# A change to a kernel

A Trainium2 kernel in raw Bass. Each change is traced through the code before it is run; then its result is given, and at the end why.

## The inputs

From the reference program:

~~~python
D_MODEL = 1024
BATCH = 1
SEQ = 128
DEPTH = 2
DEC_BATCH = 1
DEC_SEQ = 512
PAST_LEN = 128
GRID_W = 64
MIX_WIDTH = D_MODEL
CONV_CH = D_MODEL // 4
HYENA_CH = D_MODEL // 4
FOURIER_CH = D_MODEL // 4
HEAD_DIM = 64
N_Q_HEADS = (D_MODEL // 4) // HEAD_DIM
N_KV_HEADS = N_Q_HEADS // 2
Q_PER_KV = N_Q_HEADS // N_KV_HEADS
ATT_CH = N_Q_HEADS * HEAD_DIM
IN_COLS = 2 * CONV_CH + 3 * HYENA_CH + FOURIER_CH + (N_Q_HEADS + 2 * N_KV_HEADS) * HEAD_DIM
CONV_WIDTH = 31
SHORT_WIDTH = 3
HYENA_ORDER = 2
HYENA_EMB = 33
HYENA_FFN = 64
HYENA_DECAY_TARGET = 1e-2
HYENA_FAST_PCT = 0.3
HYENA_SLOW_PCT = 1.5
HYENA_SHIFT = 0.05
WINDOW = 128
ATT_BLOCK = 128
ROPE_BASE = 10000.0
N_GROUPS = 4
EXPERTS_PER_GROUP = 8
N_EXPERTS = N_GROUPS * EXPERTS_PER_GROUP
TOP_K = 2
D_EXPERT = 256
MOE_BLOCK = 256
N_MOD = 6
EPS = 1e-6
NEG_INF = -1e30
kernel_name = "hybrid_prefix_diffusion_trunk_step"
~~~

The reference program's inputs, by name, type and shape:

~~~text
x_prompt: float32 [1, 128, 1024]
x_sample: float32 [1, 512, 1024]
cache_k: float32 [1, 2, 128, 2, 64]
cache_v: float32 [1, 2, 128, 2, 64]
c: float32 [1, 1024]
c_ctx: float32 [1024]
ada_w: float32 [2, 1024, 6144]
ada_b: float32 [2, 6144]
norm1_g: float32 [2, 1024]
norm2_g: float32 [2, 1024]
w_in: float32 [2, 1024, 2048]
conv_dw_w: float32 [2, 31, 256]
conv_dw_b: float32 [2, 256]
conv_ln_g: float32 [2, 256]
conv_ln_b: float32 [2, 256]
hy_short_w: float32 [2, 3, 768]
hy_short_b: float32 [2, 768]
hy_fw1: float32 [2, 33, 64]
hy_fb1: float32 [2, 64]
hy_freq1: float32 [2, 64]
hy_fw2: float32 [2, 64, 64]
hy_fb2: float32 [2, 64]
hy_freq2: float32 [2, 64]
hy_fw3: float32 [2, 64, 1024]
hy_fb3: float32 [2, 1024]
hy_d: float32 [2, 2, 256]
attn_sink: float32 [2, 4]
w_out: float32 [2, 1024, 1024]
router_coarse_w: float32 [2, 1024, 4]
router_coarse_b: float32 [2, 4]
router_fine_w: float32 [2, 1024, 32]
router_fine_b: float32 [2, 32]
exp_gate: float32 [2, 32, 1024, 256]
exp_up: float32 [2, 32, 1024, 256]
exp_down: float32 [2, 32, 256, 1024]
norm_f_g: float32 [1024]
~~~

## The kernel

This version passes the check below. Parts that the changes do not touch are left out, as marked.

~~~python
import numpy as np
import concourse.bass as bass
from concourse import mybir
from contextlib import ExitStack
F32 = mybir.dt.float32
I32 = mybir.dt.int32
U32 = mybir.dt.uint32
ALU = mybir.AluOpType
ACT = mybir.ActivationFunctionType
AX = mybir.AxisListType
P = 128
D = 1024
KC = D // P
# ... lines 14 to 16 left out
DEPTH = 2
# ... lines 18 to 24 left out
NG, EPG, NE, FE = 4, 8, 32, 256
# ... lines 26 to 31 left out
HALF = D // 2
# ... lines 33 to 35 left out
NSTAT = NE - 2 * SLOTS
# ... lines 37 to 89 left out
def trunk(nc, io, out):
    ctx = ExitStack()
    with ctx:
# ... lines 93 to 107 left out
        ring = sb("ring", [P, 6, UNIT])
# ... lines 109 to 119 left out
        ident, ones, mean_c, tri, mask_l, mask_r = [sq[:, i, :] for i in range(6)]
# ... lines 121 to 125 left out
        grow = sb("grow", [P, DEPTH, HALF])
# ... lines 127 to 192 left out
        fabs = [at(work, 3712, 2, 2, CH), at(work, 4096, 2, 2, CH)]
# ... lines 194 to 199 stand in the diff
        rtmp = at(work, 3072, 2, HALF)
# ... lines 201 to 212 left out
        gu_units = [[(0, 1), (3, 4), (6, 7)], [(0, 1), (3, 4), (6, 7), (9, 10)]]
# ... lines 214 to 239 left out
        before = kept(NT + 1, NE)
# ... lines 241 to 247 left out
        over = rt(NE)
# ... lines 249 to 267 left out
        ps = ctx.enter_context(nc.psum_tensor("ps", [P, 8, 512], F32))
        G_dram = nc.dram_tensor("g_scratch", (DEPTH, 2, 2, 2, HALF), F32, kind="Internal").ap()
# ... lines 270 to 284 left out
        a_used = sem("a_used")
        row_ev = sem("row_ev")
        ada_t = sem("ada_t")
        mods_ok = sem("mods_ok")
# ... lines 289 to 356 left out
        hy_inv = sem("hy_inv")
        hy_zn = sem("hy_zn")
        gate_out = sem("gate_out")
# ... lines 360 to 413 left out
        per_layer = {s.num: n for s, n in (
            (a_used, 24), (row_ev, 3), (ada_t, 3), (mods_ok, 8), (par_ev, 3),
# ... lines 416 to 425 left out
            (hy_y, 6), (hy_inv, 4), (hy_zn, 4),
            (gate_out, 64), (gate_in, 32), (wo_mm, 10), (x_mid, 20), (hs_mm, 10), (hs_ev, 10),
            (hs_st[0], 48), (hs_st[1], 32), (ro_mm, 5), (ro_lg, 2), (ro_sub, 2), (ro_exp, 2), (ro_oh, 1), (ro_rank, 1), (ro_tab, 1),
            (ro_1h, 2), (ro_tm, 1), (ro_tok, 1), (ro_w, 1),
            (xg_in[0], 8 * NSTAT), (xg_in[1], 8 * NSTAT), (y_out[0], 8 * NSTAT - 16), (y_out[1], 8 * NSTAT - 16),
            (xt_mm, NSTAT), (xe_ok, NSTAT), (g_mm, NSTAT), (sg_ok, NSTAT), (hm_ok, NSTAT), (ht_mm, NSTAT),
            (he_ok, NSTAT), (y_mm, NSTAT), (ye_ok, NSTAT),
            *((s, 16) for s in yc_in), (yc_first, 5), (yc_sum, 10), (x_new, 5))}
        def nth(l, s, n):
            return per_layer[s.num] * l + n
        CONV_U, FOUR_U, ATT_U, HY_U, OUT_U = 0, 2, 3, 5, 8
# ... lines 437 to 443 stand in the diff
            return n % len(gu_units[l])
# ... lines 445 to 450 left out
        def gu_count(l, n):
            q = gu_slot(l, n)
            return w_count(l, OUT_U + q) + 32 * uses(l, gu_units, q, n + 1)
        def dn_count(l, n):
# ... lines 455 to 466 stand in the diff
            return before_[-1] + 1 if before_ else 0
# ... lines 468 to 489 left out
        def _(sp):
# ... lines 491 to 493 left out
            def ada_piece(p):
                l, b, k = p // 24, p % 24 // 8, p % 8
                if a_free(p):
                    sp.wait_ge(a_used, a_free(p))
                sp.dma_start(abuf(p, UNIT), io["ada_w"][l].rearrange("(p k) n -> p k n", k=KC)[:, k, UNIT * b:UNIT * (b + 1)]) \
                    .then_inc(a_sem(p), 16)
            def in_unit(l, j):
# ... lines 501 to 504 left out
                elif j == 6:
                    sp.wait_ge(fo_x, nth(l, fo_x, 5))
                elif j == 7:
                    sp.wait_ge(at_mm, nth(l, at_mm, 5))
                elif l == 0:
                    sp.wait_ge(a_used, 3 + j)
                w = io["w_in"][l].rearrange("(k p) n -> p k n", p=P)
                sp.dma_start(wbuf(j, k1 - k0, n), w[:, k0:k1, lo:lo + n]).then_inc(w_full[j % 4], 16)
            def out_unit(l, j):
                if j == 0:
                    sp.wait_ge(at_mm, nth(l, at_mm, 5))
                else:
                    sp.wait_ge(hy_u, nth(l, hy_u, 2 * j + 1))
                if j == 3:
                    w = io["w_out"][l][3 * CH:4 * CH, :].rearrange("(g r d) n -> g d r n", g=2, r=2)
                    for g in range(2):
                        sp.dma_start(wbuf(OUT_U + j, 2, D)[g * HD:(g + 1) * HD], w[g]).then_inc(w_full[j % 4], 16)
                    return
                w = io["w_out"][l].rearrange("(i p) n -> p i n", p=P)
                sp.dma_start(wbuf(OUT_U + j, 2, D), w[:, 2 * j:2 * j + 2, :]).then_inc(w_full[j % 4], 16)
# ... lines 525 to 527 left out
            def half_turns(l):
                sp.wait_ge(at_ev, nth(l, at_ev, 6))
# ... lines 530 to 541 stand in the diff
            table(sq, "sq", const_in)
            sp.dma_start(X[:, 0:4, :], io["x_sample"][0].rearrange("(t p) d -> p t d", p=P)).then_inc(x_in, 16)
# ... lines 544 to 546 left out
            for p in range(8):
                ada_piece(p)
            for l in range(DEPTH):
# ... lines 550 to 553 left out
                        table(dst, name, tab_in)
                in_unit(l, 2)
                in_unit(l, 3)
                if l > 0:
                    table(mix_s, "mix_s", tab_in)
                    table(inv_s, "inv_s", tab_in)
                if l == 0:
                    for dst, name in ((rope, "rope"), (inv_p, "inv_p"), (iota, "iota")):
                        table(dst, name, tab_in)
                    for p in range(8, 18):
                        ada_piece(p)
# ... lines 565 to 568 left out
                if l == 0:
                    for p in range(18, 23):
                        ada_piece(p)
# ... lines 572 to 602 stand in the diff
                    sp.dma_start(units[u_], up[e]).then_inc(done, 16)
                def down_in(n, e, done):
                    sp.dma_start(units[dn_units[l][dn_slot(l, n)]], down[e]).then_inc(done, 16)
                def gate_up_next(n):
                    gate_up_in(n, l * NE + n, gu_sem(l, n) if n < NSTAT else d_wg[n % SLOTS])
                def down_next(n):
                    down_in(n, l * NE + n, dn_sem(l, n) if n < NSTAT else d_wd[n % SLOTS])
                gate = io["exp_gate"].rearrange("l e (p k) f -> (l e) p (k f)", k=KC)
                up = io["exp_up"].rearrange("l e (p k) f -> (l e) p (k f)", k=KC)
                down = io["exp_down"].rearrange("l e (p k) f -> (l e) p (k f)", k=2)
                ahead_g, ahead_d = len(gu_units[l]), len(dn_units[l])
                sp.wait_ge(hy_inv, nth(l, hy_inv, 4))
                gate_up_next(2)
                if l:
                    down_next(2)
# ... lines 618 to 624 stand in the diff
                if l:
                    sp.wait_ge(hs_mm, nth(l, hs_mm, 10))
                    gate_up_next(3)
                for n in range(NSTAT + SLOTS - ahead_d):
                    if n + ahead_d == NSTAT and l > 0:
                        sp.wait_ge(over_clear, l)
                    if n + ahead_g < NSTAT + SLOTS:
# ... lines 632 to 636 left out
                turns = sp.value_load(nturn[0:1, 0:1], min_val=SLOTS, max_val=(NBLK - NSTAT) // SLOTS)
                with sp.Fori(1, turns) as j:
                    for s in range(SLOTS):
                        e = sp.value_load(ebi[0:1, bass.ds(j * SLOTS + (s + NSTAT), 1)], min_val=0, max_val=NE - 1)
                        sp.wait_ge(d_g, j * SLOTS + (s - 1))
                        gate_up_in(NSTAT + s, l * NE + e, d_wg[s])
                        sp.wait_ge(d_y, j * SLOTS + (s - 1))
                        down_in(NSTAT + s, l * NE + e, d_wd[s])
# ... lines 645 to 650 left out
                    sp.wait_ge(d_yout[s], turns * 16 + 16)
# ... lines 652 to 660 stand in the diff
                    sp.sem_inc(over_clear)
# ... lines 662 to 668 left out
        def _(pool):
# ... lines 670 to 705 left out
            pool.memset(grow[:, :, :], 0.0).then_inc(set_up, 1)
            pool.memset(epsc[:, :], EPS).then_inc(set_up, 1)
            pool.wait_ge(set_up, 2)
            for l in range(DEPTH):
                for r0, name in ((0, "ada_b"), (6 * KC, "norm1_g"), (7 * KC, "norm2_g")):
                    src = io[name][l].rearrange("(r p) -> r p", p=P)
                    pool.dma_start(nbrow[l][r0:r0 + src.shape[0], :], src).then_inc(cond_in, 16)
# ... lines 713 to 721 left out
            pool.wait_ge(mods_ok, 3)
# ... lines 723 to 729 left out
            for l in range(DEPTH):
# ... lines 731 to 743 left out
                if l + 1 < DEPTH:
                    pool.wait_ge(kv_out, 32 * (l + 1))
                    pool.wait_ge(hy_zn, nth(l, hy_zn, 4))
# ... lines 747 to 762 left out
                for n in range(NSTAT):
# ... lines 764 to 770 left out
                    scatter_rows(s, tabs[:, 1, n:n + 1], y_out[s] if n + SLOTS < NSTAT else d_yout[s])
# ... lines 772 to 776 left out
                turns = pool.value_load(nturn[0:1, 0:1], min_val=SLOTS, max_val=(NBLK - NSTAT) // SLOTS)
                with pool.Fori(0, turns) as j:
                    for s in range(SLOTS):
# ... lines 780 to 783 left out
                        pool.tensor_copy(icol[:, s, 0:1], tabs[:, 0, bass.ds(j * SLOTS + (SLOTS + s + NSTAT), 1)])
                        pool.tensor_copy(icol[:, s, 1:2], tabs[:, 1, bass.ds(j * SLOTS + (s + NSTAT), 1)]).then_inc(d_ic, 1)
# ... lines 786 to 804 left out
        def _(pe):
            mm = nc.tensor.matmul
            tr = nc.tensor.transpose
            def ada(p):
                l, b, k = p // 24, p % 24 // 8, p % 8
                if k == 0 and p:
                    pe.wait_ge(row_ev, 3 * l + b)
                    pe.wait_ge(mods_ok, nth(l, mods_ok, (0, 3, 5)[b]))
                pe.wait_ge(a_sem(p), a_count(p))
                w = abuf(p, UNIT)
                for g in range(4):
                    last = mm(ps[32 * g:32 * g + 32, 5, :], c_act[:, k, :], w[:, 512 * g:512 * g + 512],
                              start=(k == 0), stop=(k == KC - 1))
                last.then_inc(a_used, 1)
            def ada_columns(l, b):
                pe.wait_ge(row_ev, 3 * l + b + 1)
                if b:
# ... lines 822 to 831 stand in the diff
                pe.wait_ge(fpar_in, 128 * (l + 1))
                tr(ps[0:FFN, b + 1, LP:LP + 4], frow[:, :], ident[0:4, 0:4])
# ... lines 834 to 875 left out
            def small_parameters(l):
# ... lines 877 to 879 left out
                for c in range(2):
                    tr(ps[:, b, c * ROWS:(c + 1) * ROWS], prm[:, c * P:(c + 1) * P], ident[0:ROWS, 0:ROWS])
                mm(ps[:, b, 104:144], ones[0:1, :], brow[:, :], start=True, stop=True)
                tr(ps[:, b, 144:272], ckv[:, 0, :], ident).then_inc(hy_lay, 1)
            def columns_of_x(l, n, t, banks):
                e = norm_event(l, n, t)
                pe.wait_ge(xn_ok, e + 1)
                rows = ycomb[t][:, 1, :] if l and n == 0 else xn[t % 2]
                for q in range(2):
                    for i in range(4):
                        k, dst = 4 * q + i, ps[:, banks[q], i * P:(i + 1) * P]
                        last = tr(dst, rows[:, k * P:(k + 1) * P], ident)
                    last.then_inc(n_mm, 1)
# ... lines 893 to 898 left out
            for l in range(DEPTH):
                last = tr(ps[:, 4, 64 * l:64 * l + 64], nbrow[l], ident[0:64, 0:64])
            last.then_inc(ada_t, 1)
            for t in range(2):
                columns_of_x(0, 0, t, ((0, 1), (2, 3))[t % 2])
            ada(1)
# ... lines 905 to 907 left out
            for t in range(2, NT):
                pe.wait_ge(h_act, t - 1)
                pe.wait_ge(h_dve, t - 1)
                columns_of_x(0, 0, t, ((0, 1), (2, 3))[t % 2])
                filter_rows(0, 0, t)
                ada(t)
            filter_spectrum(0, 0, 0)
            ada(5)
            filter_spectrum(0, 0, 1)
            ada(6)
            filter_rest(0, 0)
            ada(7)
            ada_columns(0, 0)
            for l in range(DEPTH):
# ... lines 922 to 924 left out
                else:
                    pe.wait_ge(mods_ok, 3)
                pe.wait_ge(w_full[0], w_count(l, CONV_U))
                pe.wait_ge(w_full[1], w_count(l, CONV_U + 1))
                wc = [wbuf(CONV_U + h, 4, 512) for h in range(2)]
                for c in range(2):
                    for m in (2 + c, c):
                        for k in range(KC):
# ... lines 933 to 940 left out
                            place = 4 * (2 * c + (m < 2)) + k // 2
                            if l == 0 and k % 2 and 0 <= place - 1 < NT:
                                filter_rows(0, 1, place - 1)
                            elif l == 0 and k % 2 and place in (8, 10):
                                filter_spectrum(0, 1, place // 2 - 4)
                            elif l == 0 and k % 2 and place == 12:
# ... lines 947 to 952 stand in the diff
                w = wbuf(FOUR_U, KC, CH)
                pe.wait_ge(cv_glu, nth(l, cv_glu, 2))
                for t in range(NT):
# ... lines 956 to 966 stand in the diff
                for c in range(2):
                    for e in range(2):
# ... lines 969 to 972 left out
                        if l == 0:
                            ada(20 + 2 * c + e)
                for c in range(2):
                    mm(ps[:, 1 + c, 0:CH], fX[:, 4, c:CH:2], mix_p[:, 0, :], start=True, stop=True).then_inc(fo_a, 1)
                pe.wait_ge(w_full[3], w_count(l, ATT_U))
                pe.wait_ge(w_full[0], w_count(l, ATT_U + 1))
                wa = [wbuf(ATT_U + h, 4, 512) for h in range(2)]
                pe.wait_ge(fo_ae, nth(l, fo_ae, 6))
                for m, bank, col in ((0, 0, 0), (1, 1, 0), (2, 4, P)):
# ... lines 982 to 988 left out
                    if l == 0 and m == 0:
                        ada_columns(0, 2)
# ... lines 991 to 996 left out
                    last = mm(ps[:, 7, 0:256], hT[:, k, LS:T], wa[k // 4][:, k % 4, 256:512], start=(k == 0), stop=(k == KC - 1))
# ... lines 998 to 1004 stand in the diff
                        mm(ps[:, 3 + c, :], lhs, fA[:, c, q, 0:LS], start=(q == 0), stop=(q == 1))
# ... lines 1006 to 1013 left out
                for j in range(3):
                    pe.wait_ge(w_full[(HY_U + j) % 4], w_count(l, HY_U + j))
# ... lines 1016 to 1059 left out
                for i in range(NT):
                    lo, hi = max(i - 1, 0), min(i + 2, 4)
                    nk = 1 + hi - lo if i < 4 else 1
                    for h in range(4):
# ... lines 1064 to 1066 left out
                        for t in range(nk):
                            last = tr(ps[:, 4 + h % 2, t * P:(t + 1) * P], prob[:, h, t * P:(t + 1) * P], ident)
# ... lines 1069 to 1075 left out
                    for t in range(nk):
                        for kv in range(2):
                            if i == 4:
                                v = vtok[:, 4, kv * HD:(kv + 1) * HD]
                            elif t == 0:
# ... lines 1081 to 1089 left out
                for o in range(2):
                    for c in range(2):
                        if o:
                            pe.wait_ge(hy_zn, nth(l, hy_zn, c + 1))
                        for t in range(NT):
# ... lines 1095 to 1102 stand in the diff
                                  start=True, stop=True)
                    last.then_inc(hy_fz, 1)
                    for f in range(2):
                        for e in range(2):
                            for q in range(2):
                                for t in range(2):
                                    last = mm(ps[:, 2 * f + e, q * CH:(q + 1) * CH],
# ... lines 1110 to 1117 stand in the diff
                                if e == 0 and f == 0:
# ... lines 1119 to 1122 left out
                        for q in range(2):
# ... lines 1124 to 1131 stand in the diff
                    pe.wait_ge(w_full[j], w_count(l, OUT_U + j))
                wo = [wbuf(OUT_U + j, 2, D) for j in range(4)]
# ... lines 1134 to 1143 left out
                def rows_of_h(t):
                    for q in range(2):
                        for i in range(4):
                            last = tr(ps[:, 2 + q, i * P:(i + 1) * P], hT[:, 4 * q + i, t * P:(t + 1) * P], ident)
                        last.then_inc(hs_mm, 1)
                pe.wait_ge(par_in, 224 * (l + 1))
                if l == 0:
                    ada_columns(1, 0)
                for t in range(NT):
                    for h in range(2):
# ... lines 1154 to 1156 left out
                        for k in range(KC):
                            last = mm(ps[:, (4, 6, 7, 0)[n % 4], :], yT[:, k, t * P:(t + 1) * P],
# ... lines 1159 to 1174 stand in the diff
                            elif l == 0:
                                pe.wait_ge(mods_ok, nth(1, mods_ok, 3))
                            columns_of_x(l, 1, t - 1, (2, 3))
# ... lines 1178 to 1180 left out
                columns_of_x(l, 1, NT - 1, (7, 0))
# ... lines 1182 to 1196 left out
                def rows_in(s):
                    for k in range(4):
                        last = tr(ps[:, 0, k * P:(k + 1) * P], xg[:, s, k * P:(k + 1) * P], ident)
                    return last
                def gate_up(s, n):
                    w = [units[i].rearrange("p (k f) -> p k f", k=KC) for i in gu_units[l][gu_slot(l, n)]]
# ... lines 1203 to 1208 left out
                def hidden_in(s):
                    for k in range(2):
                        last = tr(ps[:, 2, k * BR:(k + 1) * BR], hid[BR:P, s, k:FE:2], ident[BR:P, BR:P])
# ... lines 1212 to 1221 left out
                for n in range(NSTAT):
# ... lines 1223 to 1226 left out
                    if l + 1 < DEPTH:
# ... lines 1228 to 1237 left out
                        elif 15 <= n < 15 + NT:
                            filter_rows(l + 1, 1, n - 15)
                        elif n in (20, 21):
                            filter_spectrum(l + 1, 1, n - 20)
                        elif n == 22:
                            filter_rest(l + 1, 1)
                        elif n == 24:
                            small_parameters(l + 1)
                    if n + 1 < NSTAT:
# ... lines 1247 to 1255 left out
                pe.wait_ge(ye_ok, nth(l, ye_ok, NSTAT))
                if l > 0:
                    pe.wait_ge(over_clear, l)
                turns = pe.value_load(nturn[0:1, 0:1], min_val=SLOTS, max_val=(NBLK - NSTAT) // SLOTS)
                pe.wait_ge(d_xg[0], 16)
                rows_in(0).then_inc(d_xt, 1)
                with pe.Fori(0, turns) as j:
                    for s in range(SLOTS):
# ... lines 1264 to 1266 left out
                        gate_up(s, NSTAT + s).then_inc(d_g, 1)
# ... lines 1268 to 1278 left out
                        down(s, NSTAT + s).then_inc(d_y, 1)
                pe.wait_ge(d_ye, turns * SLOTS + 1)
                if l + 1 < DEPTH:
# ... lines 1282 to 1284 left out
                    for t in range(NT):
                        e = norm_event(l + 1, 0, t)
# ... lines 1287 to 1293 stand in the diff
            def scaled_rows(l, n, t):
                act.wait_ge(st_dg, norm_event(l, n, t) + 1)
                rows = ycomb[t][:, 1, :] if l and n == 0 else xn[t % 2]
                A(rows, X[:, t, :], ACT.Copy, scale=stat[:, 2, n, t:t + 1]).then_inc(xn_ok, 1)
# ... lines 1298 to 1302 left out
            def modulate(l, n, t, bank):
                e = norm_event(l, n, t)
                g = 0 if t < 4 else 1
                act.wait_ge(n_mm, 2 * e + 1)
                for i in range(4):
                    last = A(hT[:, i, t * P:(t + 1) * P], ps[:, bank, i * P:(i + 1) * P], ACT.Identity,
                             scale=gain[:, l, n, i, g:g + 1], bias=mods[:, l, 2 * n, i, g:g + 1])
                last.then_inc(h_act, 1)
# ... lines 1311 to 1317 stand in the diff
            def filter_abs(l, o, t):
# ... lines 1319 to 1323 left out
            def filter_even(l, o, f):
# ... lines 1325 to 1328 left out
                A(ek[l][:, f, :, :], ps[:, FB, :].rearrange("p (q c) -> p q c", q=2), ACT.Copy).then_inc(hy_es, 1)
            def filter_store(l, o):
# ... lines 1331 to 1334 left out
                A(knew[:, :, 4, :], ps[:, FB, :].rearrange("p (q c) -> p q c", q=2), ACT.Copy).then_inc(hy_ke, 1)
# ... lines 1336 to 1346 left out
            def raw_rows(t):
                act.wait_ge(n_mm, 2 * t + 1)
                A(hT[:, 0:4, t * P:(t + 1) * P], ps[:, (0, 2)[t % 2], :].rearrange("p (k t) -> p k t", k=4), ACT.Copy).then_inc(h_act, 1)
# ... lines 1350 to 1371 left out
            ada_rows(0, 0)
            act.wait_ge(mods_ok, 3)
# ... lines 1374 to 1378 left out
            for l in range(DEPTH):
                for c in range(2):
# ... lines 1381 to 1383 left out
                    elif l == 0:
# ... lines 1385 to 1388 left out
                    act.wait_ge(cv_mm, nth(l, cv_mm, 2 * c + 1))
# ... lines 1390 to 1395 stand in the diff
                    ada_rows(0, 1)
                for t in range(NT):
                    act.wait_ge(fo_x, nth(l, fo_x, t + 1))
                    A(fX[:, t, :], ps[:, t, 0:CH], ACT.Copy).then_inc(fo_xe, 1)
                act.wait_ge(k_out, 32 * (l + 1))
                for c in range(2):
                    for e in range(2):
                        act.wait_ge(fo_a, nth(l, fo_a, 2 * c + e + 1))
                        A(feo[:, c, e, :, :], ps[:, (6, 7, 0, 3)[2 * c + e], :].rearrange("p (q t) -> p q t", q=2), ACT.Copy) \
                            .then_inc(fo_ae, 1)
                for c in range(2):
                    act.wait_ge(fo_a, nth(l, fo_a, 5 + c))
                    A(fA[:, c, :, LS:T], ps[:, 1 + c, 0:CH].rearrange("p (q t) -> p q t", q=2), ACT.Copy) \
                        .then_inc(fo_ae, 1)
                if l == 0:
                    ada_rows(0, 2)
                    act.wait_ge(ada_t, 3)
                for m in range(2):
                    act.wait_ge(at_mm, nth(l, at_mm, m + 1))
                    for (a, b), bank in ((GRP[0], m), (GRP[1], 2 + m)):
                        for h in range(2):
                            last = A(qraw[m * HD:(m + 1) * HD, h, a:b], ps[h * HD:(h + 1) * HD, bank, 0:b - a], ACT.Copy)
                        last.then_inc(at_ev, 1)
                act.wait_ge(at_mm, nth(l, at_mm, 3))
                A(kraw[:, 0:LS], ps[:, 4, :], ACT.Copy).then_inc(at_ev, 1)
                A(kraw[:, LS:T], ps[:, 2, P:2 * P], ACT.Copy).then_inc(at_ev, 1)
                act.wait_ge(at_mm, nth(l, at_mm, 4))
                A(vtok[:, 0:4, :], ps[:, 6, :].rearrange("p (t c) -> p t c", t=4), ACT.Copy).then_inc(at_ev, 1)
                act.wait_ge(at_mm, nth(l, at_mm, 5))
                A(vtok[:, 4, :], ps[:, 7, P:2 * P], ACT.Copy)
                A(kvo[:, :, :], ps[:, 7, 0:256].rearrange("p (q c) -> p q c", q=2), ACT.Copy).then_inc(at_ev, 1)
                for c in range(2):
                    act.wait_ge(fo_b, nth(l, fo_b, c + 1))
                    A(fm[:, c, 0:LS], ps[:, 3 + c, :], ACT.Copy)
                    A(fm[:, c, LS:T], ps[:, 5 + c, 0:LP], ACT.Copy).then_inc(fo_be, 1)
# ... lines 1431 to 1463 left out
                for i in range(NT):
                    nk = (3, 4, 4, 3, 1)[i]
                    for h in range(4):
# ... lines 1467 to 1469 left out
                        A(probT[:, h, 0:nk * P], ps[:, 4 + h % 2, 0:nk * P], ACT.Copy).then_inc(at_te, 1)
# ... lines 1471 to 1474 left out
                    A(yT[:, 6:8, i * P:(i + 1) * P], ps[:, 6, 0:2 * P].rearrange("p (q t) -> p q t", q=2), ACT.Copy) \
                        .then_inc(yd_ok, 1)
                for o in range(2):
                    for c in range(2):
                        act.wait_ge(hy_zt, nth(l, hy_zt, 2 * o + c + 1))
                        A(zs[:, 0:4, c * P:(c + 1) * P], ps[:, c, :].rearrange("p (t c) -> p t c", t=4), ACT.Copy)
                        A(zs[:, 4, c * P:(c + 1) * P], ps[:, 2 + c, 0:P], ACT.Copy).then_inc(hy_z, 1)
# ... lines 1482 to 1490 stand in the diff
                        if q == 0 and (l or t >= 2):
                            act.wait_ge(hs_st[t % 2], nth(l, hs_st[t % 2], 16 * (t // 2)))
                        A(htok[:, t % 2, :].rearrange("p (b k a) -> p k a b", b=KC, k=KC)[:, 4 * q:4 * q + 4, :, :],
                          ps[:, 2 + q, :].rearrange("p (k a b) -> p k a b", k=4, b=KC), ACT.Copy).then_inc(hs_ev, 1)
                    act.wait_ge(hs_ev, nth(l, hs_ev, 2 * t + 2))
                    act.dma_start(H_dram[t * P:(t + 1) * P, :], htok[:, t % 2, :]).then_inc(hs_st[t % 2], 16)
                for t in range(NT):
# ... lines 1498 to 1500 left out
                    statistics(l, 1, t, xn[t % 2])
# ... lines 1502 to 1512 stand in the diff
                act.wait_ge(ro_sub, nth(l, ro_sub, 2))
                A(emx[:, :], ediff[:, :], ACT.Exp).then_inc(ro_exp, 1)
                if l + 1 < DEPTH:
                    act.wait_ge(hy_zn, nth(l, hy_zn, 4))
# ... lines 1517 to 1520 left out
                def rows_out(s):
                    return A(xe[:, s, :, :], ps[:, 0, :].rearrange("p (k t) -> p k t", k=4), ACT.Copy)
                act.wait_ge(xt_mm, nth(l, xt_mm, 1))
                rows_out(0).then_inc(xe_ok, 1)
                for n in range(NSTAT):
# ... lines 1526 to 1528 left out
                    if n + 1 < NSTAT:
# ... lines 1530 to 1534 left out
                    A(ye[:, s, :], ps[:, 3, :], ACT.Copy).then_inc(ye_ok, 1)
                    if l + 1 < DEPTH:
                        if n == 3:
                            filter_sine(l + 1, 0)
                        elif n == 5:
                            filter_sine(l + 1, 1)
                        elif 6 <= n < 6 + NT:
                            filter_abs(l + 1, 0, n - 6)
                        elif n in (12, 13):
                            filter_even(l + 1, 0, n - 12)
                        elif n == 14:
                            filter_store(l + 1, 0)
                        elif 15 <= n < 15 + NT:
                            filter_abs(l + 1, 1, n - 15)
                        elif n in (20, 21):
                            filter_even(l + 1, 1, n - 20)
                        elif n == 22:
# ... lines 1552 to 1555 left out
                turns = act.value_load(nturn[0:1, 0:1], min_val=SLOTS, max_val=(NBLK - NSTAT) // SLOTS)
                act.wait_ge(d_xt, 1)
                rows_out(0).then_inc(d_xe, 1)
                with act.Fori(0, turns) as j:
                    for s in range(SLOTS):
# ... lines 1561 to 1566 left out
                        A(ye[:, s, :], ps[:, 3, :], ACT.Copy).then_inc(d_ye, 1)
# ... lines 1568 to 1571 left out
                def weigh(t):
                    act.wait_ge(yc_in[t], nth(l, yc_in[t], 16))
                    A(ycomb[t][:, 0, :], ycomb[t][:, 0, :], ACT.Copy, scale=wgt[0][:, t:t + 1]).then_inc(yc_first, 1)
                weigh(0)
                weigh(1)
                for t in range(NT + 2):
                    if t + 2 < NT:
                        weigh(t + 2)
# ... lines 1580 to 1586 stand in the diff
        @block.vector
        def _(dve):
# ... lines 1589 to 1602 left out
            def modulate(l, n, t, bank):
                e = norm_event(l, n, t)
                g = 0 if t < 4 else 1
                dve.wait_ge(n_mm, 2 * e + 2)
                for i in range(4):
                    last = V.tensor_scalar(hT[:, 4 + i, t * P:(t + 1) * P], ps[:, bank, i * P:(i + 1) * P],
                                           gain[:, l, n, 4 + i, g:g + 1], mods[:, l, 2 * n, 4 + i, g:g + 1], ALU.mult, ALU.add)
                last.then_inc(h_dve, 1)
            def add_bias(l, slot_, part, src):
                V.tensor_tensor(mods[:, l, slot_, :, :], src, bc(nb[:, l, part, :], 2), ALU.add).then_inc(mods_ok, 1)
            def norm_gain(l, n, ready):
# ... lines 1614 to 1625 stand in the diff
                    for part in range(2):
                        add_bias(l, part, part, src[:, 2 * part:2 * part + 2, :, 0:2])
                else:
                    src = ps[:, 5, 0:256].rearrange("p (q j r) -> p j q r", q=4, j=2)
                    add_bias(l, b + 1, b + 2, src[:, :, :, 0:2])
                if b != 1:
                    norm_gain(l, b // 2, 2 if b == 0 else 7)
# ... lines 1633 to 1707 left out
            conditioning(0, 0)
            for l in range(DEPTH):
# ... lines 1710 to 1729 left out
                    small_parameters(0)
# ... lines 1731 to 1738 stand in the diff
                                            prmT[:, c, R_DWB:R_DWB + 1], ALU.mult, ALU.add).then_inc(cv_tap, 1)
# ... lines 1740 to 1810 left out
                for o in range(2):
# ... lines 1812 to 1842 left out
                    for c in range(2):
                        dve.wait_ge(hy_inv, nth(l, hy_inv, 2 * o + c + 1))
# ... lines 1845 to 1850 left out
                        V.tensor_tensor(u[c], u[c], u[2 + 2 * o + c], ALU.mult).then_inc(hy_zn, 1)
# ... lines 1852 to 1859 left out
                def choose(a, b):
# ... lines 1861 to 1894 left out
                    if b == NT:
# ... lines 1896 to 1914 stand in the diff
                choose(EARLY, NT)
# ... lines 1916 to 1956 left out
                step(V.tensor_scalar(nturn[:, 1:2], cum[:, NE - 1:NE], float(NE - NSTAT + 1), None, ALU.add))
# ... lines 1958 to 1974 left out
                for n in range(NSTAT):
# ... lines 1976 to 1980 left out
                    if l + 1 < DEPTH:
                        if n == 2:
                            filter_sine(l + 1, 0)
                        elif n == 4:
                            filter_sine(l + 1, 1)
                        elif 6 <= n < 6 + NT:
# ... lines 1987 to 1989 left out
                        elif n in (12, 13):
                            filter_sums(l + 1, 0, n - 12)
                        elif n == 14:
                            filter_norm(l + 1, 0)
                        elif 15 <= n < 15 + NT:
                            filter_window(l + 1, 1, n - 15)
                        elif n in (20, 21):
                            filter_sums(l + 1, 1, n - 20)
                        elif n == 22:
                            filter_norm(l + 1, 1)
                        elif n == 24:
# ... lines 2001 to 2003 left out
                turns = dve.value_load(nturn[0:1, 0:1], min_val=SLOTS, max_val=(NBLK - NSTAT) // SLOTS)
# ... lines 2005 to 2014 left out
                for t in range(NT + 2):
# ... lines 2016 to 2024 left out
                    if t < NT:
                        dve.wait_ge(yc_sum, nth(l, yc_sum, 2 * t + 1))
# ... lines 2027 to 2033 stand in the diff
                            dve.wait_ge(tab_in, 160)
# ... lines 2035 to 2060 left out
~~~

## The check

Each version is built for the chip and then run in the instruction-level simulator with its race detector on. The run must end, and the outputs must be finite and agree with the reference within bounds. A version can fail by a data race, a semaphore race, a deadlock, NaN or inf, wrong values, a read of memory that it has not written, or a refusal by the build. The simulator fills memory that was never written with NaN and refuses most reads of bytes that still belong to an earlier tile.

## Change 1, to the kernel above

~~~diff
--- before.py
+++ after.py
@@ -194,6 +194,7 @@
         fsum = [at(work, 4736, 2, 2, CH), at(work, 5120, 2, 2, CH)]
         FB = 6
         adarow = at(work, 7168, HALF)
+        adarow_l = [adarow, grow[:, 0, :]]
         nbrow = [at(work, 5760 + l * P, P)[0:8 * KC, :] for l in range(DEPTH)]
         xn = [at(work, 2048, D), at(work, 6144, D)]
         g1b = at(work, 0, 2, D)
@@ -437,7 +438,8 @@
         def wbuf(j, *dims):
             return at(ring[:, j % 4, :], 0, *dims)
         def w_count(l, j):
-            return 16 * (2 + 3 * l + j // 4) + 16 * ((j % 4 == 3) * l + (j == OUT_U + 3)) + l * 32 * uses(0, gu_units, j % 4, NSTAT)
+            return 16 * (2 + 3 * l + j // 4) + 16 * ((j % 4 == 3) * l + (j == OUT_U + 3)) + l * 32 * uses(0, gu_units, j % 4, NSTAT) \
+                + 16 * l * apos[32:40].count(j % 4)
         def uses(l, slots, q, n):
             return len([i for i in range(n) if i % len(slots[l]) == q])
         def gu_slot(l, n):
@@ -455,12 +457,15 @@
             q = dn_slot(l, n)
             earlier = 16 * l * uses(0, dn_units, q, NSTAT) if q < SLOTS else 16 * apos.count(4)
             return earlier + 16 * uses(l, dn_units, q, n + 1)
-        apos = [(4, 5, 0, 1, 2, 3)[p] if p < 6 else 4 if 24 <= p < 32 else 4 + p % 2 for p in range(24 * DEPTH)]
+        apos = [(4, 5, 0, 1, 2, 3)[p] if p < 6 else 4 if 24 <= p < 32 or p >= 40 else (4, 5, 2, 3)[p % 4] if p >= 32
+                else 4 + p % 2 for p in range(24 * DEPTH)]
         def abuf(p, *dims):
             return at(ring[:, apos[p], :], 0, *dims)
         def a_sem(p):
             return w_full[apos[p]] if apos[p] < 4 else a_full[apos[p] - 4]
         def a_count(p):
+            if p >= 32 and apos[p] < 4:
+                return w_count(1, apos[p]) - 16 - 16 * apos[p:40].count(apos[p]) + 16
             return 16 * (apos[:p].count(apos[p]) + 1)
         def a_free(p):
             before_ = [n for n in range(p) if apos[n] == apos[p]]
@@ -530,12 +535,12 @@
                 sp.wait_ge(cv_glu, nth(l, cv_glu, 2))
                 for b in range(4):
                     sp.dma_start(qkrot[32 * b:32 * b + 32, :, :], qkraw[32 * (b ^ 1):32 * (b ^ 1) + 32, :, 0:LS]).then_inc(at_rot, 16)
-            def gates_out(l):
-                sp.wait_ge(mods_ok, nth(l, mods_ok, 8))
-                for r in range(2):
-                    for g in range(2):
-                        sp.dma_start(G_dram[l, r, g], grow[64 * r + g:64 * r + 64:32, l, :]).then_inc(gate_out, 16)
+            def gates_out(l, r):
+                sp.wait_ge(mods_ok, nth(l, mods_ok, (5, 8)[r]))
+                for g in range(2):
+                    sp.dma_start(G_dram[l, r, g], grow[64 * r + g:64 * r + 64:32, l, :]).then_inc(gate_out, 16)
             def gate_rows(l, r, dst):
+                sp.wait_ge(gate_out, nth(l, gate_out, 32 * r + 32))
                 src = G_dram[l, r].rearrange("(a g) h c -> a (g h c)", a=1).to_broadcast([P, 2 * D])
                 sp.dma_start(dst.rearrange("p g d -> p (g d)"), src).then_inc(gate_in, 16)
             table(feat, "feat", const_in)
@@ -572,31 +577,24 @@
                 in_unit(l, 6)
                 if l == 0:
                     ada_piece(23)
-                    ada_piece(24)
+                ada_piece(24 + 16 * l)
                 half_turns(l)
                 in_unit(l, 7)
                 out_unit(l, 0)
                 out_unit(l, 1)
                 out_unit(l, 2)
-                gates_out(l)
+                gates_out(l, 0)
                 sp.wait_ge(hy_u, nth(l, hy_u, 7))
                 spectra(l, 0)
                 out_unit(l, 3)
-                if l == 0:
-                    ada_piece(25)
-                    ada_piece(26)
+                ada_piece(25 + 16 * l)
+                ada_piece(26 + 16 * l)
                 sp.wait_ge(hy_y, nth(l, hy_y, 3))
                 spectra(l, 1)
-                if l == 0:
-                    for p in range(27, 33):
-                        ada_piece(p)
+                for p in range(27, 32):
+                    ada_piece(p + 16 * l)
                 sp.wait_ge(hy_y, nth(l, hy_y, 6))
-                sp.wait_ge(gate_out, nth(l, gate_out, 64))
                 gate_rows(l, 0, g1b)
-                if l == 0:
-                    sp.wait_ge(hy_zn, nth(l, hy_zn, 4))
-                    for p in range(33, 48):
-                        ada_piece(p)
                 def gate_up_in(n, e, done):
                     g, u_ = gu_units[l][gu_slot(l, n)]
                     sp.dma_start(units[g], gate[e]).then_inc(done, 16)
@@ -618,7 +616,8 @@
                 sp.wait_ge(wo_mm, nth(l, wo_mm, 10))
                 gate_up_next(0)
                 down_next(0)
-                sp.wait_ge(a_used, 24 * DEPTH)
+                gates_out(l, 1)
+                sp.wait_ge(a_used, 32 + 16 * l)
                 gate_up_next(1)
                 down_next(1)
                 gate_rows(l, 1, g2b)
@@ -652,9 +651,13 @@
                 yrow = Y_dram.rearrange("(t p k) d -> t p (k d)", p=P, k=TOPK)
                 for t in range(NT):
                     sp.dma_start(ycomb[t].rearrange("p k d -> p (k d)"), yrow[t]).then_inc(yc_in[t], 16)
+                    if l + 1 < DEPTH and t:
+                        ada_piece(31 + t)
                 if l + 1 < DEPTH:
                     in_unit(l + 1, 0)
                     in_unit(l + 1, 1)
+                    for p in range(36, 40):
+                        ada_piece(p)
                 if l + 1 < DEPTH:
                     sp.wait_ge(over_done, 4 * (l + 1))
                     sp.sem_clear(over_range)
@@ -822,10 +825,10 @@
                     pe.wait_ge(mods_ok, nth(l, mods_ok, (0, 4, 6)[b]))
                 for q in range(4):
                     if b == 0:
-                        last = tr(ps[:, (4, 2)[l], q * P:(q + 1) * P], adarow[:, q * P:(q + 1) * P], ident)
+                        last = tr(ps[:, (4, 2)[l], q * P:(q + 1) * P], adarow_l[l if b else 0][:, q * P:(q + 1) * P], ident)
                     else:
                         r = 64 if b == 1 else 0
-                        last = tr(ps[:, 5, 64 * q:64 * q + 64], adarow[r:r + 64, q * P:(q + 1) * P], ident[r:r + 64, r:r + 64])
+                        last = tr(ps[:, 5, 64 * q:64 * q + 64], adarow_l[l if b else 0][r:r + 64, q * P:(q + 1) * P], ident[r:r + 64, r:r + 64])
                 last.then_inc(ada_t, 1)
             def filter_first(l):
                 b = FB
@@ -947,6 +950,8 @@
                                 filter_rest(0, 1)
                             if l == 0 and k % 4 == 3:
                                 ada(8 + place // 2)
+                            elif l and k == KC - 1 and place in (3, 7):
+                                ada(38 + place // 4)
                 if l == 0:
                     small_parameters(0)
                 pe.wait_ge(w_full[2], w_count(l, FOUR_U))
@@ -956,11 +961,10 @@
                     for k in range(KC):
                         last = mm(ps[:, t, 0:CH], hT[:, k, of_tile(t)], w[:, k, :], start=(k == 0), stop=(k == KC - 1))
                     last.then_inc(fo_x, 1)
-                    if l == 0:
-                        if t == 0:
-                            ada_columns(0, 1)
-                        else:
-                            ada(15 + t)
+                    if t == 0:
+                        ada_columns(l, 1)
+                    elif l == 0:
+                        ada(15 + t)
                 pe.wait_ge(tab_in, 112 + 32 * l)
                 pe.wait_ge(par_ev, 3 * (l + 1))
                 pe.wait_ge(fo_xe, nth(l, fo_xe, 5))
@@ -998,7 +1002,7 @@
                 last.then_inc(at_mm, 1)
                 pe.wait_ge(fo_ac, nth(l, fo_ac, 4))
                 pe.wait_ge(at_ev, nth(l, at_ev, 8))
-                pe.wait_ge(mods_ok, 8 * (l + 1))
+                pe.wait_ge(mods_ok, nth(l, mods_ok, (8, 5)[l]))
                 for c in range(2):
                     for q in range(2):
                         lhs = mix_c[:, c, q * P:(q + 1) * P]
@@ -1095,8 +1099,7 @@
                             bank, col = (c, t * P) if t < 4 else (2 + c, 0)
                             last = tr(ps[:, bank, col:col + P], u[c][:, of_tile(t)], ident)
                         last.then_inc(hy_zt, 1)
-                    if l == 0:
-                        ada(24 + 4 * o)
+                    ada(24 + 16 * l + 4 * o)
                     pe.wait_ge(hy_z, nth(l, hy_z, 2 * (o + 1)))
                     for q in range(2):
                         last = mm(ps[:, 4, q * CH:(q + 1) * CH], fwd_p[:, 0, q * LP:(q + 1) * LP], zs[:, 4, :],
@@ -1110,8 +1113,7 @@
                                               fwd_s[:, 2 * e + t, q * CH + f * P:q * CH + (f + 1) * P], zs[:, 2 * e + t, :],
                                               start=(t == 0), stop=(t == 1))
                         last.then_inc(hy_fz, 1)
-                    if l == 0:
-                        ada(25 + 4 * o)
+                    ada(25 + 16 * l + 4 * o)
                     for c in range(2):
                         for e in range(2):
                             for f in range(2):
@@ -1124,8 +1126,7 @@
                             last = mm(ps[:, (4, 3)[c], 0:P], yspec[:, q, 4, c * P:(c + 1) * P], inv_p[:, q, :],
                                       start=(q == 0), stop=(q == 1))
                         last.then_inc(hy_inv, 1)
-                        if l == 0:
-                            ada(26 + 4 * o + c)
+                        ada(26 + 16 * l + 4 * o + c)
                 pe.wait_ge(hy_zn, nth(l, hy_zn, 4))
                 pe.wait_ge(ya_ok, nth(l, ya_ok, 4))
                 for j in range(4):
@@ -1159,16 +1160,8 @@
                                       wo[k // 2][:, k % 2, h * HALF:(h + 1) * HALF], start=(k == 0), stop=(k == KC - 1))
                             if k == KC - 1:
                                 last.then_inc(wo_mm, 1)
-                            if l == 0 and k % 4 == 3:
-                                place = 2 * n + k // 4
-                                if 1 <= place <= 8:
-                                    ada(31 + place)
-                                elif place == 9:
-                                    ada_columns(1, 1)
-                                elif 10 <= place <= 17:
-                                    ada(30 + place)
-                                elif place == 18:
-                                    ada_columns(1, 2)
+                        if l and n == 0:
+                            ada_columns(1, 2)
                         if h == 0 and t >= 1:
                             if t >= 2:
                                 pe.wait_ge(hs_ev, nth(l, hs_ev, 2 * (t - 1)))
@@ -1287,7 +1280,9 @@
                         if t >= 2:
                             pe.wait_ge(h_act, e - 1)
                             pe.wait_ge(h_dve, e - 1)
-                        columns_of_x(l + 1, 0, t, ((4, 5), (6, 7))[t % 2])
+                        columns_of_x(l + 1, 0, t, ((0, 1), (2, 3))[t % 2])
+                        for p in ((), (32,), (33, 34), (35,), (36, 37))[t]:
+                            ada(p)
         @block.scalar
         def _(act):
             A = nc.scalar.activation
@@ -1311,7 +1306,7 @@
             def ada_rows(l, b):
                 act.wait_ge(a_used, 24 * l + 8 * b + 8)
                 r0, r1 = ((0, P), (64, P), (0, 64))[b]
-                A(adarow[r0:r1, :], ps[r0:r1, 5, :], ACT.Copy).then_inc(row_ev, 1)
+                A(adarow_l[l if b else 0][r0:r1, :], ps[r0:r1, 5, :], ACT.Copy).then_inc(row_ev, 1)
             def filter_sine(l, n):
                 act.wait_ge(hy_phase, 2 * l + n + 1)
                 A((h1, h2)[n][l][0:FFN, :], fa_[l][0:FFN, :], ACT.Sin).then_inc(hy_sine, 1)
@@ -1390,6 +1385,8 @@
                     A(sig[:, c, 0:LS], ps[:, 2 + c, :], ACT.Sigmoid).then_inc(cv_sig, 1)
                 if l == 0:
                     filter_store(0, 1)
+                else:
+                    ada_rows(1, 1)
                 act.wait_ge(cv_mm, nth(l, cv_mm, 4))
                 A(sig[:, :, LS:T], ps[:, 4, 2 * P:4 * P].rearrange("p (c t) -> p c t", c=2), ACT.Sigmoid).then_inc(cv_sig, 1)
                 if l == 0:
@@ -1482,9 +1479,8 @@
                     for f in range(2):
                         act.wait_ge(hy_fz, nth(l, hy_fz, 3 * o + 2 + f))
                         A(ez[:, f, :, :], ps[:, 2 * f, :].rearrange("p (q c) -> p q c", q=2), ACT.Copy).then_inc(hy_ez, 1)
-                if l == 0:
-                    act.wait_ge(hy_inv, nth(l, hy_inv, 4))
-                    ada_rows(1, 0)
+                act.wait_ge(hy_inv, nth(l, hy_inv, 4))
+                ada_rows(1, 2 * l)
                 def store_rows(t):
                     for q in range(2):
                         act.wait_ge(hs_mm, nth(l, hs_mm, 2 * t + q + 1))
@@ -1502,11 +1498,9 @@
                     scaled_rows(l, 1, t)
                     if t:
                         store_rows(t - 1)
-                    if l == 0 and t == 1:
-                        ada_rows(1, 1)
+                    if t == 0:
+                        act.wait_ge(mods_ok, nth(l, mods_ok, 8))
                     modulate(l, 1, t, 2 if t < NT - 1 else 7)
-                    if l == 0 and t == 3:
-                        ada_rows(1, 2)
                 store_rows(NT - 1)
                 act.wait_ge(ro_sub, nth(l, ro_sub, 1))
                 A(gexp[:, :, :], gt[:, :, :], ACT.Exp).then_inc(ro_exp, 1)
@@ -1580,7 +1574,7 @@
                     if l + 1 < DEPTH and 1 <= t <= NT:
                         scaled_rows(l + 1, 0, t - 1)
                     if l + 1 < DEPTH and t >= 2:
-                        modulate(l + 1, 0, t - 2, (4, 6)[t % 2])
+                        modulate(l + 1, 0, t - 2, (0, 2)[t % 2])
                     if t < NT:
                         act.wait_ge(x_new, nth(l, x_new, t + 1))
                         statistics(l + 1, 0, t, ycomb[t][:, 1, :])
@@ -1614,12 +1608,14 @@
                 dve.wait_ge(mods_ok, nth(l, mods_ok, ready))
                 V.scalar_tensor_tensor(out=gain[:, l, n, :, :], in0=mods[:, l, 2 * n + 1, :, :], scalar=1.0,
                                        in1=bc(nb[:, l, 6 + n, :], 2), op0=ALU.add, op1=ALU.mult).then_inc(mods_ok, 1)
+            def gate_row(l, b):
+                r0 = 0 if b == 1 else 64
+                dve.wait_ge(a_used, 24 * l + 8 * b + 8)
+                V.tensor_tensor(grow[r0:r0 + 64, l, :], grow[r0:r0 + 64, l, :], ps[r0:r0 + 64, 5, :], ALU.add) \
+                    .then_inc(mods_ok, 1)
             def conditioning(l, b):
-                if b:
-                    r0 = 0 if b == 1 else 64
-                    dve.wait_ge(a_used, 24 * l + 8 * b + 8)
-                    V.tensor_tensor(grow[r0:r0 + 64, l, :], grow[r0:r0 + 64, l, :], ps[r0:r0 + 64, 5, :], ALU.add) \
-                        .then_inc(mods_ok, 1)
+                if b and (l, b) != (1, 2):
+                    gate_row(l, b)
                 dve.wait_ge(ada_t, 3 * l + b + 2)
                 if b == 0:
                     src = ps[:, (4, 2)[l], :].rearrange("p (q j r) -> p j q r", q=4, j=4)
@@ -1731,8 +1727,8 @@
                 dve.wait_ge(cv_glu, nth(l, cv_glu, 2))
                 dve.wait_ge(par_ev, 3 * (l + 1))
                 for j in range(TAPS):
-                    if l == 0 and j in (3, 18):
-                        conditioning(0, 1 if j == 3 else 2)
+                    if j == 3 or j == 18 and l == 0:
+                        conditioning(l, 1 if j == 3 else 2)
                     for c in range(2):
                         if j == 0:
                             V.tensor_scalar(acc[:, c, :], glu[:, c, j:j + CONV], prmT[:, c, j:j + 1],
@@ -1896,19 +1892,19 @@
                         last.then_inc(ro_oh, 1)
                 V.memset(both[:, NT, :], 0.0)
                 step(V.memset(before[:, 0, :], 0.0))
+                if l:
+                    gate_row(1, 2)
                 dve.wait_ge(gate_in, nth(l, gate_in, 16))
                 for t in range(NT):
                     if t == NT - 1:
                         choose(0, EARLY)
                     residual(t, 0)
-                    if l == 0 and t == 0:
-                        conditioning(1, 0)
-                    if l == 0 and t == 2:
-                        conditioning(1, 1)
+                    if t == 0:
+                        conditioning(1, 2 * l)
+                    if t == 1:
+                        dve.wait_ge(mods_ok, nth(l, mods_ok, 8))
                     if t:
                         modulate(l, 1, t - 1, 3)
-                    if l == 0 and t == 4:
-                        conditioning(1, 2)
                     residual(t, 1)
                     root(l, 1, t).then_inc(st_dg, 1)
                 modulate(l, 1, NT - 1, 0)
@@ -2027,7 +2023,7 @@
                         V.tensor_tensor(ycomb[t][:, 0, :], ycomb[t][:, 0, :], g2b[:, t // 4, :], ALU.mult).then_inc(yc_sum, 1)
                     if l + 1 < DEPTH:
                         if t >= 2:
-                            modulate(l + 1, 0, t - 2, (5, 7)[t % 2])
+                            modulate(l + 1, 0, t - 2, (1, 3)[t % 2])
                     elif 1 <= t <= NT:
                         i = t - 1
                         if i == 0:
~~~

### Trace

1. Hunks in the diff's order.
- `adarow_l`: the layer-1 b=1,2 rows now stage in `grow[:, 0, :]`.
- `w_count`: adds the layer-1 ring pieces to `w_full[2]` and `w_full[3]`.
- `apos` and `a_count`: pieces 32..39 go to ring slots 4,5,2,3,4,5,2,3, and pieces 40..47 to slot 4.
- SP `gates_out(l, r)` and `gate_rows`: G_dram in halves, on `gate_out` and `mods_ok`.
- SP piece schedule: 24..31 in layer 0, 32..39 at its end, 40..47 in layer 1; the wait becomes `a_used` 32+16l.
- PE: new `ada` places, new `ada_columns` places, `columns_of_x` banks 0..3, bank 5 for ada.
- ACT: `ada_rows(1,1)` in the layer-1 convolution, `ada_rows(1, 2*l)` after hyena, a `mods_ok` wait, and modulate banks (0,2).
- DVE: `gate_row`, moved `conditioning`, modulate banks (1,3).

2. Order of `a_used`. PE calls 0..23, then 24+4o, 25+4o, 26+4o+c (24..31), then 32, 33, 34, 35, 36, 37 at the tail. The layer-1 convolution has k=7 places 3, 7, 11, 15, so `ada(38 + place // 4)` gives 38 and 39. Hyena gives 40..47. The order is monotone, so `a_free(p)` and the `ada_rows` waits at 32, 40 and 48 hold their meaning.

3. Counts on `w_full[2]`. Does `a_count` agree? `w_count(1,2)` counts up to and including `in_unit(1,2)`. The old base is 80 + 32*uses, and the two pieces 34 and 38 add 32. `a_count(34)` is that minus 16, minus 32, plus 16: the value after the first piece. `a_count(38)` is `w_count(1,2)` minus 16. Slot 3: pieces 35 and 39 likewise, the extra 16 coming from the double DMA of `out_unit(0,3)`. The arithmetic assumes the DMAs land in order, piece 34, piece 38, `in_unit(1,2)`.

4. `mods_ok` chain. Layer 1 has (1,0) for 3 increments, (1,1) for 2, `gate_row(1,2)` 1, bias 1, gain 1: 8 in all. `ada_columns(1,1)` waits row_ev 5 and layer count 4; `ada_columns(1,2)` waits row_ev 6 and count 6. `gate_row(1,2)` stands before DVE's `gate_in` wait, so PE can proceed after n==0. SP's `gates_out(1,1)` at count 8 follows conditioning at t=0. DVE's (1,1) at j=3 waits ada_t 6, met by PE in the Fourier part at t==0. No cycle appears.

5. `grow[:, 0, :]` as staging. `gates_out(0,1)` reads it; `gate_rows(0,1)` waits for its full 64 on `gate_out`, then `gate_in` feeds g2b and the layer-0 sum, ahead of ACT's layer-1 work through `x_new`. The b=1 write covers rows 64:128 and the b=1 transpose reads r=64; b=2 uses 0:64 on both sides. Closed. `grow[:, 1, :]` is zeroed by the Pool memset.

6. Bank 5 and tail banks. `ada(32)` waits row_ev 4 and mods_ok 11, met by layer 0's `ada_rows(1, 0)` and conditioning(1,0). At b=2 ACT reads partitions 0:64 and DVE 64:128; the Trainium skill's PSUM page says different quadrants of a bank do not collide. The tail columns use banks 0..3; PE first waits `d_ye` at turns*SLOTS+1, and `xn_ok` comes from ACT after its expert loop in queue order. No clash is seen in the printed lines.

7. Ring slots at the end of layer 0. Pieces 32..35 follow the `d_yout` waits, when the expert weights have been used. `ada_piece(36)` waits a_used 33, 37 waits 34, 38 waits 35, 39 waits 36. All are met by the PE tail calls 32..35. Slots 0 and 1 take `in_unit(1,0)` and `in_unit(1,1)`, and no piece goes there. Slot 4 pieces 40..47 each wait for the previous use.

8. Who frees slots 2 and 3 after pieces 38 and 39? After `ada_piece(39)` SP does `sp.wait_ge(over_done, 4 * (l + 1))`, clears, then in the next trip issues `in_unit(l, 2)` and `in_unit(l, 3)`. `wbuf(2, ...)` is `ring[:, 2, :]`, the very bytes of `abuf(38)`. The printed waits of `in_unit` are for j==6, for j==7, and `elif l == 0: sp.wait_ge(a_used, 3 + j)`. At l=1, j=2 no printed branch waits. A wait for a_used 39 would be needed, and 40 for slot 3.

9. Can another wait cover it? `over_done` belongs to the end of layer 0, where `sp.sem_clear(over_range)` follows; PE reads piece 38 only in the layer-1 convolution at place 3, after four groups of two k steps. The last SP wait naming a_used is 36 (from piece 39), which proves pieces up to 35 used. The start of `in_unit` (501 to 504) and 550 to 553 are left out and unchanged. The earlier kernel had no piece in slot 2 or 3 at this time, and at l=0 j=2 and 3 fall to the a_used branch, so the omitted first branch does not cover those j at l=0. A special l=1 wait on a later event there cannot be excluded, but nothing printed points to one.

10. Consequence. DMA 38 writes ring slot 2, and `in_unit(1,2)` writes it again with no wait on DMA 38's completion and none on PE's read in `ada(38)`. The Trainium skill's DMA page states that DMAs, even on one queue, are not ordered in their writes and that the completion semaphore is the ordering. So there is a write-write conflict, and a write against the matmul read of `w[:, 512 * g:...]`. Slot 3 with 39 repeats it.

11. The same pair also shares `w_full[2]`: PE's wait at `a_count(38)` could be filled partly by increments of `in_unit(1,2)`. That is a semaphore race as well, but it arises from the same missing wait, and the overlapping writes come at the issue of the second DMA.

12. Weighing. The schedule, counts, banks and staging close; the unguarded refill of slots 2 and 3 does not. It is present on every schedule in which the omitted `in_unit` lines hold no new-style wait. The forecast is a data race on `ring[:, 2, :]` at the start of layer 1, with the semaphore race on `w_full[2]` second.

Verdict before the run: it fails with a data race (chance of passing: 14 in 100).

### Result

The version failed with a data race.

~~~text
RaceCondition: Single-core race (core 0)
WRITE(ring) without proper synchronization with prior op WRITE(ring) that updates w_full2 to 384, but this WRITE only waited on w_full2 >= 368. Both are SDMA packets (numbered per (queue, engine) ring, over the whole run, in the order their producers registered them): prior is packets on HWDGE queue of SP (qSPDynamicHW) engines 0,1,2,3,4,5,6,7,8,9,10,11,12,13,14,15 (#192 on engine 0); current is packets on HWDGE queue of SP (qSPDynamicHW) engines 0,1,2,3,4,5,6,7,8,9,10,11,12,13,14,15 (#194 on engine 0): same ring (engine 0), but no packet from #192 up to (not including) #194 carries DMB or WB, [cut]
Prior Instruction I-420 :  SP DMACopy wait:S[a_used]>=35 out=[dt.float32@ring_set+4096:[[12288, 128], [1, 2048]]] in=[dt.float32@in_ada_w_set+6330368:[[49152, 128], [1, 2048]]] queue=qSPDynamicHW mode=Copy oob_is_err=True cce_op=AluOpType.bypass single_packet=False ant_dge_precooked=True  update:S[w_full2]+=16
Current Instruction I-426 :  SP DMACopy out=[dt.float32@ring_set+4096:[[12288, 128], [256, 8], [1, 256]]] in=[dt.float32@in_w_in_set+2098432:[[2048, 128], [262144, 8], [1, 256]]] queue=qSPDynamicHW mode=Copy oob_is_err=True cce_op=AluOpType.bypass single_packet=False ant_dge_precooked=True  update:S[w_full2]+=16
~~~

## Trying a fix

Steps 8 to 10 found it: `I-420` is piece 38 (`w_full2` 384), `I-426` is `in_unit(1, 2)`, knowing only 368. Slots 2 and 3 need `a_used` 39 and 40. `down_next(2)`, likely on piece 47's semaphore by `dn_count`, needs 48. The message is cut.

~~~diff
--- before.py
+++ after.py
@@ -514,4 +514,6 @@
                 elif l == 0:
                     sp.wait_ge(a_used, 3 + j)
+                if l and j in (2, 3):
+                    sp.wait_ge(a_used, 37 + j)
                 w = io["w_in"][l].rearrange("(k p) n -> p k n", p=P)
                 sp.dma_start(wbuf(j, k1 - k0, n), w[:, k0:k1, lo:lo + n]).then_inc(w_full[j % 4], 16)
@@ -613,4 +615,5 @@
                 gate_up_next(2)
                 if l:
+                    sp.wait_ge(a_used, 32 + 16 * l)
                     down_next(2)
                 sp.wait_ge(wo_mm, nth(l, wo_mm, 10))
~~~

`a_used` 39 and 40 follow the matmuls on pieces 38 and 39, which waited for their DMAs, so each refill follows both write and read. PE reaches them with `in_unit(1, 0)` and `in_unit(1, 1)` already issued; `ada(47)` needs only piece 47, issued earlier. No printed wait closes a cycle. The risk is a left-out wait or a further fault in layer 1, which the first run never reached; passing is likelier than not. Chance of passing: 77 in 100.

The patched version passed the check.

The pass confirms that the waits for `a_used` 39 and 40 cure the reported overlap; the patched version was not run on a chip. They give up prefetching units 2 and 3 before PE has used pieces 38 and 39. The wait before `down_next(2)` rests on a left-out `dn_sem` and was not tested alone. The forecast says "layer 1, which the first run never reached", but `I-426` is layer 1's `in_unit(1, 2)`.

## Why change 1 failed

The deciding rule is that on one ring a later write is not ordered after an earlier write; the Trainium skill's DMA page leaves that order to the completion semaphore. Before the change no layer-1 piece lay in slots 2 and 3: their only pieces, 4 and 5, were guarded by `sp.wait_ge(a_used, 3 + j)` at l=0.

On a chip the later write could mix with or replace the weights of a piece that PE had yet to read.

The trace in hindsight. The forecast rested on the right cause, which steps 8 to 10 found. Steps 8 and 9 had left open the left-out start of `in_unit`; the result settles that no sufficient wait was hidden there. Step 12 says "The schedule, counts, banks and staging close", which is likely false: no step tested `down_next(2)`, released by `hy_inv` 4, against `ada(47)`, which comes after that increment. By `dn_count` the two likely share a semaphore; no run reported it.

Step 11's mixed count on `w_full[2]` was real by the code but not reported. The patched version lacks it, since the refill is issued only after `a_used` 39, and so after PE's wait for piece 38.

To carry over. When prefetches are moved into a shared ring, list the next writer of each slot and check that its issuing queue waits, directly or through a chain of waits, for the last reader of the new piece. Counts that add up on the consumer's side do not order two DMAs.
